# A change to a kernel

A Trainium2 kernel in raw Bass. Each change is traced through the code before it is run; then its result is given, and at the end why.

## The inputs

From the reference program:

~~~python
D_MODEL = 1024
BATCH = 1
SEQ = 512
DEPTH = 2
GRID_W = 64
CTX_LEN = 256
N_MIXERS = 4
MIX_CONV = 0
MIX_POOL = 1
MIX_MLA = 2
MIX_CHUNK = 3
BRANCH = D_MODEL
EPS = 1e-6
CONV_WIDTH = 31
POOL_WINDOWS = (2, 4, 8, 16)
POOL_GROUP = BRANCH // len(POOL_WINDOWS)
MLA_HEADS = D_MODEL // 128
MLA_NOPE = 128
MLA_ROPE = 64
MLA_V = 128
MLA_Q_RANK = 3 * D_MODEL // 8
MLA_KV_RANK = D_MODEL // 4
MLA_KVC = MLA_KV_RANK + MLA_ROPE
MLA_SCALE = (MLA_NOPE + MLA_ROPE) ** -0.5
ROPE_THETA = 10000.0
Q_BLOCK = 128
CHUNK = 128
CHUNK_GROUPS = 8
CHUNK_GC = BRANCH // CHUNK_GROUPS
N_MIXERS_2 = 2
FOURIER_GROUPS = 4
FOURIER_GROUP_DIM = D_MODEL // FOURIER_GROUPS
RET_HEADS = 4
RET_QK_DIM = D_MODEL // RET_HEADS
RET_V_DIM = 2 * RET_QK_DIM
RET_CHUNK = 128
ROPE_BASE = 10000.0
D_FF = -(-8 * D_MODEL // (3 * 256)) * 256
_drawn_inputs = setup_inputs
def setup_inputs(seed=0):
    out = dict(first_inputs(seed))
    for name, value in second_inputs(seed + 1).items():
        if name != "x":
            out[name + "_2"] = value
    return out
def setup_inputs(seed=0):
    import zlib
    import numpy as np
    out = dict(_drawn_inputs(seed))
    spreads = {}
    factors = {'norm_g': 3.66,
     'b_mod': 6.531,
     'cv_db': 8.0,
     'cv_ln_g': 8.0,
     'cv_ln_b': 24.666,
     'pl_scale': 6.11,
     'b_ada_2': 3.622,
     'norm_mix_g_2': 56.96,
     'norm_ffn_g_2': 7.585,
     'final_norm_g_2': 7.746,
     'b_ada_final_2': 4.284}
    for name, (base, spread) in spreads.items():
        noise = np.random.default_rng([zlib.crc32(name.encode()), seed]).standard_normal(out[name].shape)
        drawn = base * np.exp(spread * noise) if base else spread * noise
        out[name] = jnp.asarray(drawn.astype(out[name].dtype))
    for name, factor in factors.items():
        out[name] = (out[name] * factor).astype(out[name].dtype)
    return out
~~~

## The kernel

This version passes the check below. Parts that the changes do not touch are left out, as marked.

~~~python
from contextlib import ExitStack
import numpy as np
import concourse.bass as bass
from concourse import mybir
F32 = mybir.dt.float32
F32R = mybir.dt.float32r
ALU = mybir.AluOpType
ACT = mybir.ActivationFunctionType
P = 128
T = 512
D = 1024
DC = D // P
EPS = 1e-6
TAPS = 31
HALO = TAPS // 2
ROW = T + 2 * HALO
# ... lines 17 to 21 left out
DK = D // HEADS
DV = 2 * DK
# ... lines 24 to 27 left out
UNIT = 1024
# ... lines 29 to 31 left out
V_C = 0
V_BIAS = V_C + 2 * DC
V_GAIN = V_BIAS + MOD_COLS
V_DW = V_GAIN + 7 * DC
V_DB = V_DW + TAPS * DC
V_LNG = V_DB + DC
V_LNB = V_LNG + DC
# ... lines 39 to 45 stand in the diff
G_START = 4
FIRST_PLACES = 10
BY_VECTOR = 2
def due(j, first):
    upto = lambda j: 0 if j < first else min(j + 1, 2 * (j - first + 1))
    return range(upto(j - 1), upto(j))
def sums_before(m):
# ... lines 53 to 59 left out
def head_order(of):
    out = []
    for h in range(HEADS):
        out += [of("qk", h), of("v", h), of("sc", h)]
        if 0 < h < HEADS - 1:
            out.append(of("ro", h - 1))
        out += [of("g", h), of("av", h)]
    return out + [of("ro", HEADS - 2), of("ro", HEADS - 1)]
# ... lines 68 to 75 left out
R0, _ = starts(
    [("cv_ab", 16), ("cv_g", 8), ("cv_out", 8), ("pl_v", 8), ("pl_g", 8), ("pl_grp", 8), ("pl_out", 8),
     ("fr_1", 8), ("fr_2", 12), ("fr_out", 8)] + both_ffn(0, lambda n: 2 * n, 8)
    + head_order(lambda kind, h: (f"{kind}{h}", 8 if kind == "ro" else 4))
# ... lines 80 to 83 left out
Z0, _ = starts(
# ... lines 85 to 87 left out
ZH = Z0["q2"] - Z0["q1"]
# ... lines 89 to 95 left out
STATS = ["n0", "cv", "n1", "n2", "n3", "n4"] + [f"h{h}" for h in range(HEADS)] + ["n5", "n6"]
ST = {name: i for i, name in enumerate(STATS)}
# ... lines 98 to 103 left out
H0 = {n: DC * i for i, n in enumerate((0, 1, 3, 4, 5, 6))}
TW = T // 2 + 2
TAPS_FIRST = TAPS + 1 + 4 * TAPS
TAPS_LEFT = TAPS_FIRST + 2 * (TAPS - PE_TAPS)
def build_program(nc, t):
    with ExitStack() as ctx:
        sem = lambda name: ctx.enter_context(nc.semaphore(name))
        sb = lambda name, shape, dt=F32: ctx.enter_context(nc.sbuf_tensor(name, shape, dt))
        w_raw = sb("w_raw", [P, SLOTS, UNIT])
        w_hi = sb("w_hi", [P, SLOTS, UNIT], F32R)
        w_lo = sb("w_lo", [P, SLOTS, UNIT], F32R)
        x = sb("x", [P, DC, T])
        h_hi = sb("h_hi", [P, DC, T], F32R)
        h_lo = sb("h_lo", [P, DC, T], F32R)
        f_hi = sb("f_hi", [P, 8, T], F32R)
        sq = sb("sq", [P, T])
        ssum = sb("ssum", [P, T])
        diag = sb("diag", [P, T])
        rb = sb("rb", [P, T])
        ident = sb("ident", [P, P])
        ones = sb("ones", [P, P])
        vec = sb("vec", [P, V_COLS])
        c_1 = sb("c_1", [P, DC])
        c_2 = sb("c_2", [P, DC])
        mraw = sb("mraw", [P, MOD_COLS])
        mtmp = sb("mtmp", [P, SLOTS])
        mod = sb("mod", [P, MOD_COLS])
        aff = sb("aff", [P, DC])
        stdev = sb("stdev", [P, 4])
        rstd = sb("rstd", [P, 4])
        eps = sb("eps", [P, 1])
        spare = sb("spare", [P, 1])
        sign = sb("sign", [P, 2])
        sh = sb("sh", [P, DC, 2], F32R)
        sh_raw = sb("sh_raw", [P, 4 * GROUPS])
        sh_sum = sb("sh_sum", [P, 2 * GROUPS])
        def phase(*parts, above=8 * T):
            with ExitStack() as s:
                if above:
# ... lines 143 to 149 stand in the diff
            ("cv_acc", [P, DC, T], F32), ("cv_g", [P, DC, T], F32))
        _, m_buf, z_buf, s_buf, pl_v, pl_s, pl_cnt, pl_g = phase(
            ("under_pl", [P, SLOTS * UNIT], F32),
            ("m_buf", [P, 2, T], F32), ("z_buf", [P, 2, T], F32), ("s_buf", [P, 2, T], F32),
            ("pl_v", [P, 2, T + 2 * PAD], F32), ("pl_s", [P, 2, T + 2 * PAD], F32),
            ("pl_cnt", [P, len(WINDOWS), T], F32), ("pl_g", [P, DC, T], F32))
        first_place = lambda n: (
            mods_ring[:, n, :] if n < SLOTS else
            cv_acc[:].rearrange("p (s c) n -> p s (c n)", s=SLOTS)[:, n - SLOTS, :] if n < 2 * SLOTS else
            cv_y[:, (n - 2 * SLOTS + 2) * UNIT:(n - 2 * SLOTS + 3) * UNIT] if n < FIRST_PLACES else
# ... lines 160 to 162 left out
        _, _, fr_hi, fr_lo, ab_hi, ab_lo = phase(
# ... lines 164 to 166 left out
        yh, sg, _, rot, mask, qk_hi, qk_lo, v_hi, v_lo = phase(
# ... lines 168 to 170 left out
            ("v_hi", [P, 4, DV], F32R), ("v_lo", [P, 4, DV], F32R))
        table = lambda b: b[:].rearrange("p (s c) n -> p s (c n)", s=SLOTS)[:, :, 0:2 * TW]
        tab_hi, tab_lo = table(h_hi), table(h_lo)
        ps = lambda name: ctx.enter_context(nc.psum_tensor(name, [P, T], F32))
        bank = [ps(f"bank{b}") for b in range(SLOTS)]
        ps_stat, ps_bc = ps("ps_stat"), ps("ps_bc")
        fr_bank = bank + [ps_bc, ps_stat] + bank[2:]
        c_all = ctx.enter_context(nc.psum_tensor("c_all", [P, 2 * T], F32))
        raw_in = [sem(f"raw_in{s}") for s in range(SLOTS)]
        mods_in = [sem(f"mods_in{s}") for s in range(SLOTS)]
        first_in = [sem(f"first_in{n}") for n in range(FIRST_PLACES)]
        x_in = [sem(f"x_in{b}") for b in range(4)]
        vec_in, cnt_in, fr_in, rot_in, mask_in, y_out = (
            sem(n) for n in ("vec_in", "cnt_in", "fr_in", "rot_in", "mask_in", "y_out"))
        hi_done = sem("hi_done")
        lo_done = sem("lo_done")
        unit_used = sem("unit_used")
        tile_done = sem("tile_done")
        left = [sem(f"left_bank{b}") for b in range(SLOTS)]
        zeroed, const_ready, c_ready = sem("zeroed"), sem("const_ready"), sem("c_ready")
        msum_step, msum_copied = sem("msum_step"), sem("msum_copied")
        c_diag_ready, c_all_done = sem("c_diag_ready"), sem("c_all_done")
        first_sum, first_mod, x_sum = sem("first_sum"), sem("first_mod"), sem("x_sum")
        x_used, gain_ready = sem("x_used"), sem("gain_ready")
        rb_ready, xr_ready = sem("rb_ready"), sem("xr_ready")
        mod_step = sem("mod_step")
# ... lines 197 to 203 stand in the diff
            sem(n) for n in ("stat_done", "std_ready", "rstd_ready", "bc_done", "mean_done", "centered", "scaled"))
        m_ready, hh_ready, hl_ready = sem("m_ready"), sem("hh_ready"), sem("hl_ready")
        z_ready, zh_ready, zl_ready = sem("z_ready"), sem("zh_ready"), sem("zl_ready")
        halo_ready, y_ready, tap_done, ln_silu = sem("halo_ready"), sem("y_ready"), sem("tap_done"), sem("ln_silu")
# ... lines 208 to 213 stand in the diff
        def wait_unit(eng, name, n, i=0, per=SLOTS):
            eng.wait_ge(unit_used, per * i + (U0[name] + n + 1))
        def wait_left(eng, name, n, i=0, per=SLOTS):
            eng.wait_ge(left[n % SLOTS], (per // SLOTS) * i + ((R0[name] + n) // SLOTS + 1))
        def at(buf, i):
            return buf[:, i, :] if isinstance(i, int) else buf[:, bass.ds(i, 1), :].rearrange("p a n -> p (a n)")
        block = ctx.enter_context(nc.Block())
        @block.sync
        def _(sp):
            def four(name, a, first, width=UNIT, i=0, per_u=SLOTS, per_a=SLOTS, fresh=False):
                for s in range(SLOTS):
                    if not fresh:
                        sp.wait_ge(lo_done, per_u * i + (U0[name] + s + 1 - SLOTS))
                    src = a[bass.ds(per_a * i + (first + s), 1)].rearrange("a p n -> p (a n)")
                    sp.dma_start(w_raw[:, s, 0:width], src).then_inc(raw_in[s], 16)
# ... lines 229 to 231 left out
            def mods(g, i=0, per=1):
                for s in range(SLOTS):
                    if isinstance(g, int) and g == G_START:
                        sp.wait_ge(first_sum, FIRST_PLACES + s + 1)
                    else:
                        sp.wait_ge(msum_step, SLOTS * per * i + (SLOTS * (g - 1 - G_START) + s + 1))
                    src = t["w_mods"][bass.ds(SLOTS * per * i + (SLOTS * g + s), 1)].rearrange("a p n -> p (a n)")
                    sp.dma_start(mods_ring[:, s, :], src).then_inc(mods_in[s], 16)
            def first_blocks(a, b):
                for n in range(a, b):
                    if n >= FIRST_PLACES:
                        sp.wait_ge(first_sum, n - FIRST_PLACES + 1)
                    sp.dma_start(first_place(n), t["w_mods"][n]).then_inc(first_in[n % FIRST_PLACES], 16)
            sp.dma_start(vec[:], t["vectors"]).then_inc(vec_in, 16)
            for b in range(4):
                sp.dma_start(x[:, 2 * b:2 * b + 2, :], t["x_t"][:, 2 * b:2 * b + 2, :]).then_inc(x_in[b], 16)
            four("cv_ab", t["cv_ab"], 0, fresh=True)
            first_blocks(0, 2 * DC)
            four("cv_ab", t["cv_ab"], 0, i=1)
            mods(4)
# ... lines 252 to 257 stand in the diff
            four(later("cv_out", 0), t["cv_out"], 0)
            mods(6)
            four(later("cv_out", 1), t["cv_out"], SLOTS)
            mods(7)
            mods(8)
            mods(9)
            four(later("pl_v", 0), t["pl_v"], 0)
            sp.wait_ge(zl_ready, Z0["cv"] + DC)
            sp.dma_start(pl_cnt[:], t["pl_cnt"]).then_inc(cnt_in, 16)
            sp.dma_start(fr_raw, t["dft_feature"]).then_inc(fr_in, 16)
# ... lines 268 to 290 left out
            def ffn(layer, g):
                first_in = 0
                for p, n in enumerate(PARTS):
                    with sp.Fori(0, n // 2) as i:
# ... lines 295 to 301 left out
                    with sp.Fori(0, 2) as i:
# ... lines 303 to 310 left out
            def mask_load(h):
                sp.dma_start(mask[:], t["decay"][bass.ds(h, 1)].rearrange("a p n -> p (a n)")).then_inc(mask_in, 16)
            sp.wait_ge(zl_ready, Z0["f02"] + PARTS[2])
            sp.dma_start(rot[:], t["rotary"]).then_inc(rot_in, 16)
# ... lines 315 to 319 left out
            sp.wait_ge(zl_ready, Z0["p0"] + 4)
            mask_load(1)
            four("v1", t["ret"], 20)
            with sp.Fori(0, HEADS - 2) as h:
# ... lines 324 to 326 left out
                sp.wait_ge(zl_ready, ZH * h + (Z0["p1"] + 4))
# ... lines 328 to 330 left out
            for n in (HEADS - 2, HEADS - 1):
                four(f"ro{n}", t["ret"], 16 * n + 12)
            ffn(1, g)
            for c in range(DC):
                sp.wait_ge(out_ready, c + 1)
                sp.dma_start(t["y_t"][:, c, :], x[:, c, :]).then_inc(y_out, 16)
            sp.wait_ge(y_out, 16 * DC)
        @block.gpsimd
        def _(pool):
# ... lines 340 to 348 left out
            def lo_part(u, s):
                pool.wait_ge(hi_done, u + 1)
                pool.tensor_tensor(w_lo[:, s, :], w_raw[:, s, :], w_hi[:, s, :].bitcast(F32),
# ... lines 352 to 357 left out
            pool.wait_ge(hl_ready, DC)
            rows = cv_y[:].rearrange("p (c n) -> p c n", c=DC)
            pool.memset(rows[:, :, 0:HALO], 0.0)
            pool.memset(rows[:, :, HALO + T:ROW], 0.0).then_inc(halo_ready, 1)
# ... lines 362 to 413 left out
        def _(act):
            def refill(name, s, i=0, per=SLOTS):
                u = U0[name] + s + SLOTS
                if u >= N_UNITS:
                    return
                act.wait_ge(raw_in[u % SLOTS], 16 * (per // SLOTS) * i + 16 * (u // SLOTS + 1))
                act.wait_ge(unit_used, per * i + (u + 1 - SLOTS))
                act.activation(w_hi[:, u % SLOTS, :], w_raw[:, u % SLOTS, :], ACT.Copy).then_inc(hi_done, 1)
            def square(stat, c, src, i=0, per=0):
                if SS0[stat] + c:
                    act.wait_ge(sum_step, per * i + (SS0[stat] + c))
                if c == 0 and ST[stat]:
                    act.wait_ge(stat_done, i + ST[stat])
                act.activation(sq[:], src, ACT.Square).then_inc(sq_ready, 1)
            def load_table(function):
                act.activation(spare[:], eps[:], function)
            def std(stat, n):
                act.wait_ge(stat_done, stat + 1)
                act.wait_ge(const_ready, 1)
                act.activation(stdev[:], ps_stat[:, 0:4], ACT.Sqrt, bias=eps[:], scale=1.0 / n).then_inc(std_ready, 1)
            def norm(n):
                for c in range(DC):
                    act.wait_ge(m_ready, H0[n] + c + 1)
                    act.activation(h_hi[:, c, :], m_buf[:, c % 2, :], ACT.Identity,
                                   bias=mod[:, SHIFT[n] + c:SHIFT[n] + c + 1]).then_inc(hh_ready, 1)
            def hi(dst, q):
                act.activation(dst, z_buf[:, q, :], ACT.Copy).then_inc(zh_ready, 1)
# ... lines 441 to 479 left out
            def first_hi(u):
                act.wait_ge(raw_in[u], 16)
                act.activation(w_hi[:, u, :], w_raw[:, u, :], ACT.Copy).then_inc(hi_done, 1)
            def first_h(c):
                bias = mod[:, c:c + 1]
                if c < BY_VECTOR:
                    act.wait_ge(first_mod, 2 * c + 2)
                    act.wait_ge(m_ready, c + 1)
                    act.activation(h_hi[:, c, :], m_buf[:, c % 2, :], ACT.Identity, bias=bias).then_inc(hh_ready, 1)
# ... lines 489 to 492 left out
                act.wait_ge(hl_ready, max(c - 1, 1))
                act.activation(m[:], cv_g[:, c, :], ACT.Identity, bias=bias, scale=aff[:, c:c + 1]).then_inc(m_ready, 1)
                act.wait_ge(m_ready, c + 1)
                act.activation(h_hi[:, c, :], m[:], ACT.Copy).then_inc(hh_ready, 1)
# ... lines 497 to 507 left out
            def ab(i):
                for q in range(2):
# ... lines 510 to 512 left out
                    act.activation(cv_g[:, 2 * q, :], bank[2 * q][:], ACT.Copy).then_inc(left[2 * q], 1)
                    refill("cv_ab", 2 * q, i)
                    wait_unit(act, "cv_ab", 2 * q + 1, i)
                    act.activation(cv_g[:, 2 * q + 1, :], bank[2 * q + 1][:], ACT.Sigmoid).then_inc(left[2 * q + 1], 1)
# ... lines 517 to 528 left out
            def gate_tile(j):
                wait_unit(act, "cv_g", j)
                act.activation(cv_g[:, j, :], bank[j % SLOTS][:], ACT.Silu).then_inc(left[j % SLOTS], 1)
# ... lines 532 to 549 left out
            for c in range(DC + 1):
                if c in (2, 5):
                    gate_tile(SLOTS + 2 + c // 3)
                if c < DC:
                    act.wait_ge(scaled, c + 1)
# ... lines 555 to 562 left out
            for j in range(DC):
# ... lines 564 to 568 left out
                act.activation(pl_v[:, j % 2, PAD:PAD + T], bank[j % SLOTS][:], ACT.Copy).then_inc(left[j % SLOTS], 1)
# ... lines 570 to 572 left out
            for j in range(DC):
                wait_unit(act, "pl_g", j)
                act.activation(pl_g[:, j, :], bank[j % SLOTS][:], ACT.Silu).then_inc(left[j % SLOTS], 1)
# ... lines 576 to 590 left out
            act.wait_ge(rstd_ready, ST["n2"] + 1)
# ... lines 592 to 595 left out
            for k in range(GROUPS):
# ... lines 597 to 602 left out
                u = bank[3 * k % SLOTS]
# ... lines 604 to 611 left out
                n = bank[(3 * k + 1) % SLOTS]
# ... lines 613 to 619 left out
                refill("fr_2", k)
            out("fr_out", "n3")
            std(ST["n3"], D)
            norm(3)
            def ffn(layer, stat):
                for p, n in enumerate(PARTS):
                    name = f"in{layer}{p}"
                    with act.Fori(0, n // 2) as i:
                        for q in range(2):
                            wait_unit(act, name, 2 * q, i)
                            act.wait_ge(left[2 * q + 1], i + R0[name] // SLOTS)
                            act.activation(s_buf[:, q, :], bank[2 * q][:], ACT.Silu).then_inc(left[2 * q], 1)
                            refill(name, 2 * q, i)
# ... lines 633 to 635 left out
                            refill(name, 2 * q + 1, i)
                    out(f"out{layer}{p}", stat if p == len(PARTS) - 1 else None)
            ffn(0, "n4")
            std(ST["n4"], D)
            norm(4)
            def v_and_scores(h, n, first_refill):
                for s in range(first_refill if n else 3, 3):
                    refill(f"v{n}", s, h, UH)
                for j in range(4):
                    if j < 3:
                        act.wait_ge(v_done, 3 * h + (3 * n + j + 1))
                    else:
                        for s in range(first_refill, 3 if n == 0 else first_refill):
                            refill(f"v{n}", s, h, UH)
                        wait_unit(act, f"v{n}", 3, h, UH)
                    act.activation(v_hi[:, j, :], bank[j][:], ACT.Copy).then_inc(vh_ready, 1)
                refill(f"v{n}", 3, h, UH)
# ... lines 653 to 655 left out
            def gate_silu(name, s, h=0):
                wait_unit(act, name, s, h, UH)
                act.activation(sg[:, s, :], bank[s][:], ACT.Silu).then_inc(left[s], 1)
                refill(name, s, h, UH)
            def copy_result(h, n):
                for j in range(4):
                    act.wait_ge(tile_done, 8 * h + (TD_HEAD + 8 * n + 4 + j + 1))
                    act.activation(yh[:, j, :], bank[j][:], ACT.Copy).then_inc(left[j], 1)
# ... lines 664 to 667 left out
            for s in range(SLOTS):
                refill("qk0", s)
# ... lines 670 to 673 left out
            def middle(h, n):
# ... lines 675 to 677 left out
                refill(f"qk{n + 1}", 0, h, UH)
                head_squares(h, n)
                refill(f"qk{n + 1}", 1, h, UH)
                for half in range(2):
# ... lines 682 to 684 left out
                    if half == 0:
                        refill(f"qk{n + 1}", 2, h, UH)
                        std(h + ST[f"h{n}"], DV)
                        refill(f"qk{n + 1}", 3, h, UH)
                refill(f"v{n + 1}", 0, h, UH)
                refill(f"v{n + 1}", 1, h, UH)
# ... lines 691 to 694 left out
            middle(0, 0)
            with act.Fori(0, HEADS - 2) as h:
                for s in range(SLOTS):
                    refill("ro0", s, h, UH)
                middle(h, 1)
            h = HEADS - 1
# ... lines 701 to 714 stand in the diff
            for j in range(DC):
                wait_left(act, name, j)
                square("n5", j, x[:, j, :])
                if j % 2:
                    refill(name, j // 2)
            std(ST["n5"], D)
            norm(5)
            ffn(1, "n6")
            std(ST["n6"], D)
            for c in range(DC):
                act.wait_ge(m_ready, H0[6] + c + 1)
# ... lines 726 to 728 left out
        def _(v):
# ... lines 730 to 759 left out
            def scaled_lo(dst_hi, dst_lo, stat, chunks):
                for c in chunks:
# ... lines 762 to 764 left out
            def inverse(stat):
                v.wait_ge(std_ready, stat + 1)
                v.reciprocal(rstd[:], stdev[:]).then_inc(rstd_ready, 1)
            def norm(n, stat, lo=True):
                if STATS[stat] not in AHEAD:
                    prepare(n)
                inverse(stat)
                v.wait_ge(aff_ready, n)
                v.wait_ge(bc_done, SPREAD[STATS[stat]] + 1)
                for c in range(DC + 1):
                    if c < DC:
                        if c >= 2:
                            v.wait_ge(hl_ready if lo else out_ready, (H0[n] if lo else 0) + c - 1)
                        v.scalar_tensor_tensor(m_buf[:, c % 2, :], x[:, c, :], aff[:, c:c + 1], ps_bc[:],
                                               ALU.mult, ALU.mult).then_inc(m_ready, 1)
                    if c and lo:
                        v.wait_ge(hh_ready, H0[n] + c)
                        v.scalar_tensor_tensor(h_lo[:, c - 1, :], m_buf[:, (c - 1) % 2, :],
                                               mod[:, SHIFT[n] + c - 1:SHIFT[n] + c],
                                               h_hi[:, c - 1, :].bitcast(F32), ALU.add,
                                               ALU.subtract).then_inc(hl_ready, 1)
# ... lines 786 to 804 left out
            def z_free(z, i=0, per=0):
                if not isinstance(i, int) or per * i + z >= 2:
                    v.wait_ge(zl_ready, per * i + (z - 1))
            def lo(dst, hi, z, q, i=0, per=0):
                v.wait_ge(zh_ready, per * i + (z + 1))
                v.tensor_tensor(dst, z_buf[:, q, :], hi, ALU.subtract).then_inc(zl_ready, 1)
            def out(name, n, stat, per_unit=1, g=None, upto=2, ahead=None, first=0, shift=None):
                for j in range(DC):
                    if g is not None and j < upto:
# ... lines 814 to 820 stand in the diff
                        add_square(stat, j)
                    if ahead is not None:
                        if j == first and shift:
                            shift_lo(int(stat[1]), shift)
                        scaled_lo(*ahead, stat, due(j, first))
            def first_sums(c):
# ... lines 827 to 836 left out
            def first_lo(c):
                v.wait_ge(hh_ready, c + 1)
                h = h_hi[:, c, :].bitcast(F32)
                if c < BY_VECTOR:
                    v.scalar_tensor_tensor(h_lo[:, c, :], m_buf[:, c % 2, :], mod[:, c:c + 1], h, ALU.add,
                                           ALU.subtract).then_inc(hl_ready, 1)
                else:
                    v.tensor_tensor(h_lo[:, c, :], (ps_stat, ps_bc)[c % 2][:], h, ALU.subtract).then_inc(hl_ready, 1)
# ... lines 845 to 855 left out
            inverse(ST["n0"])
# ... lines 857 to 869 left out
            def first_tap(q, c, k, bias=True):
                y, weight = cv_y[:, c * ROW + k:c * ROW + k + T], vec[:, V_DW + DC * k + c:V_DW + DC * k + c + 1]
# ... lines 872 to 876 left out
            def later_tap(q, c, k, out=None):
                if isinstance(k, int):
                    y, weight = cv_y[:, c * ROW + k:c * ROW + k + T], vec[:, V_DW + DC * k + c:V_DW + DC * k + c + 1]
                else:
                    y, weight = cv_y[:, bass.ds(k + c * ROW, T)], vec[:, bass.ds(DC * k + (V_DW + c), 1)]
# ... lines 882 to 896 left out
            for chunks in DVE_CHUNKS[1:]:
                first = PE_TAPS if chunks == DVE_CHUNKS[-1] else 0
                last = TAPS - 1
                v.wait_ge(y_ready, chunks[-1] + 1)
                for q, c in enumerate(chunks):
                    v.wait_ge(tap_done, done + (q - 1 if done > TAPS + 1 else 0))
                    first_tap(q, c, first)
                with v.Fori(first + 1, last) as k:
                    for q, c in enumerate(chunks):
                        v.wait_ge(tap_done, 2 * k + (done + q + 1 - 2 * (first + 1)))
                        later_tap(q, c, k)
                for q, c in enumerate(chunks):
# ... lines 909 to 912 left out
            v.wait_ge(pe_taps, 1)
            for q, c in enumerate(DVE_CHUNKS[-1]):
                v.wait_ge(tap_done, done + q - 1)
                v.tensor_tensor(cv_acc[:, c, :], bank[q][:], cv_acc[:, c, :], ALU.add).then_inc(tap_done, 1)
# ... lines 917 to 932 left out
            for c in range(DC + 2):
                if c < DC:
                    v.tensor_tensor(cv_acc[:, c, :], cv_acc[:, c, :], ps_bc[:], ALU.mult).then_inc(scaled, 1)
# ... lines 936 to 953 left out
            v.wait_ge(hh_ready, 2 * DC)
            v.wait_ge(hl_ready, 2 * DC)
# ... lines 956 to 1006 left out
            v.wait_ge(rstd_ready, ST["n2"] + 1)
# ... lines 1008 to 1020 left out
            for k in range(GROUPS):
                v.wait_ge(tile_done, 8 + 3 * k + 3)
                wait_left(v, "fr_2", 3 * k)
                for q in range(2):
                    z_free(Z0["fr"] + 2 * k + q)
                    done = (z_ready, left[(3 * k + 2) % SLOTS])[q]
                    both_halves(q, bank[(3 * k + 2) % SLOTS]).then_inc(done, 1)
# ... lines 1028 to 1058 left out
            def rotary(half, h, n):
                b0, b1 = bank[2 * half], bank[2 * half + 1]
                z0 = Z0["qk0"] + 2 * half if n == 0 else Z0[f"{'qk'[half]}{n}"]
# ... lines 1062 to 1085 left out
            def head_rest(h, n):
                for j in range(4):
                    v.wait_ge(vh_ready, 4 * h + (4 * n + j + 1))
                    v.tensor_tensor(v_lo[:, j, :], bank[j][:], v_hi[:, j, :].bitcast(F32),
                                    ALU.subtract).then_inc(left[j], 1)
                v.wait_ge(mask_in, 16 * h + 16 * (n + 1))
                for j in range(5):
                    if j < 4:
                        v.wait_ge(tile_done, 8 * h + (TD_HEAD + 8 * n + j + 1))
                        z_free(Z0[f"p{n}"] + j, h, ZH)
                        v.tensor_tensor(z_buf[:, j % 2, :], bank[j][:], mask[:, (3 - j) * P:(3 - j) * P + T],
                                        ALU.mult).then_inc(left[j], 1)
                    if j:
                        m = j - 1
                        lo(f_lo[:, 4 + m, :], f_hi[:, 4 + m, :].bitcast(F32), Z0[f"p{n}"] + m, m % 2, h, ZH)
            def head_add(h, n, tiles=range(DC)):
                for j in tiles:
                    wait_unit(v, f"ro{n}", j // 2, h, UH)
                    v.scalar_tensor_tensor(x[:, j, :], bank[j % SLOTS][:], gate(4, j), x[:, j, :],
                                           ALU.mult, ALU.add).then_inc(left[j % SLOTS], 1)
# ... lines 1106 to 1114 left out
            def head_center(h, n):
                v.wait_ge(mean_done, h + (n + 2))
                for j in range(4):
                    v.scalar_tensor_tensor(yh[:, j, :], ps_bc[:], -1.0 / DV, yh[:, j, :],
# ... lines 1119 to 1122 left out
            def head_gate(h, n):
                for j in range(4):
                    wait_left(v, f"g{n}", j, h, RH)
                    v.tensor_tensor(yh[:, j, :], yh[:, j, :], sg[:, j, :], ALU.mult).then_inc(scaled, 1)
            def head_result(h, n, y_hi, y_lo):
                z0 = Z0[f"y{n}"]
                v.wait_ge(bc_done, h + (SPREAD[f"h{n}"] + 1))
                for j in range(5):
                    if j < 4:
                        v.wait_ge(scaled, 4 * h + (DC + 4 * n + j + 1))
# ... lines 1133 to 1142 left out
            def middle(h, n):
# ... lines 1144 to 1147 left out
                inverse(h + ST[f"h{n}"])
# ... lines 1149 to 1152 left out
            middle(0, 0)
            with v.Fori(0, HEADS - 2) as h:
                head_add(h, 0)
                middle(h, 1)
            h = HEADS - 1
            head_sum(0, h)
            head_center(0, h)
# ... lines 1160 to 1170 stand in the diff
            norm(6, ST["n6"], lo=False)
        @block.tensor
        def _(pe):
            def three(out, w_h, w_l, m_h, m_l, start, stop):
                pe.matmul(out, w_h, m_h, start=start, stop=False)
                pe.matmul(out, w_h, m_l, start=False, stop=False)
                return pe.matmul(out, w_l, m_h, start=False, stop=stop)
# ... lines 1178 to 1182 left out
                pe.wait_ge(lo_done, per * i + (U0[name] + n + 1))
            def tile(s, k, a_hi, a_lo, chunks, offset=0):
                w = slice((offset + k) * P, (offset + k + 1) * P)
                return three(bank[s][:], w_hi[:, s, w], w_lo[:, s, w], a_hi[:, k, :], a_lo[:, k, :],
                             k == 0, k == chunks - 1)
            def four_tiles(name, first, a_hi, a_lo, chunks=DC, i=0, ready=None, together=SLOTS, upto=None):
# ... lines 1189 to 1213 stand in the diff
            def columns(src, start, stop):
                for j in range(4):
                    last = pe.matmul(ps_stat[:, j:j + 1], src[:, j * P:(j + 1) * P], ones[:, 0:1],
                                     start=start and j == 0, stop=stop and j == 3)
                return last
            def stat(name, i=0, per=0):
# ... lines 1220 to 1227 left out
                keep_busy(BUSY["std"], ps_bc)
# ... lines 1229 to 1237 left out
            def out(name, a_hi, a_lo, ready, together=SLOTS):
                four_tiles(name, 0, a_hi, a_lo, ready=ready, together=together)
                four_tiles(name, SLOTS, a_hi, a_lo)
# ... lines 1241 to 1252 left out
            pe.wait_ge(vec_in, 16)
            keep_busy(BUSY["std"], bank[0])
            spread(ST["n0"])
            keep_busy(BUSY["first norm"], bank[0])
            four_tiles("cv_ab", 0, h_hi, h_lo, ready=h_part(0), upto=DC - 2)
            with pe.Fori(1, 4) as i:
# ... lines 1259 to 1269 stand in the diff
            pe.wait_ge(tap_done, TAPS_FIRST)
            for c in (0, 2, 3, 4, 5, 1, 6, 7):
                if c == 1:
                    pe.wait_ge(pool_tap, TAPS)
                if c >= 6:
                    pe.wait_ge(tap_done, TAPS_LEFT + c - 5)
                last = pe.matmul(bank[2][:], ones[:], cv_acc[:, c, :], start=c == 0, stop=c == DC - 1)
# ... lines 1277 to 1280 left out
            between = {5: lambda: pair_columns(0), 8: lambda: pair_columns(1), 11: lambda: pair_columns(2),
                       14: lambda: pair_columns(3), 19: lambda: spread(ST["cv"])}
            for s in range(SLOTS):
# ... lines 1284 to 1287 left out
                for k in range(DC):
                    last = tile(s, k, h_hi, h_lo, DC)
                    if k == DC - 1:
                        last.then_inc(unit_used, 1)
                    if DC * s + k + 1 in between:
                        between[DC * s + k + 1]()
            out("cv_out", f_hi, f_lo, z_part("cv"), together=2)
            stat("n1")
            spread(ST["n1"])
            keep_busy(BUSY["norm"], ps_stat)
            for name in ("pl_v", "pl_g"):
                for b in range(2):
                    four_tiles(name, SLOTS * b, h_hi, h_lo, ready=h_part(1) if (name, b) == ("pl_v", 0) else None)
# ... lines 1301 to 1303 left out
            for k in range(GROUPS):
                unit_ready("pl_grp", k)
                for d in range(2):
                    bank_ready("pl_grp", 2 * k + d)
                    for c in range(2):
                        w = slice(c * GD + d * P, c * GD + (d + 1) * P)
                        pe.wait_ge(zl_ready, Z0["pv"] + 2 * k + c + 1)
                        last = three(bank[(2 * k + d) % SLOTS][:], w_hi[:, k, w], w_lo[:, k, w],
                                     f_hi[:, 2 * k + c, :], f_lo[:, 2 * k + c, :], c == 0, c == 1)
                last.then_inc(unit_used, 1)
            out("pl_out", h_hi, h_lo, z_part("pg"), together=2)
            pe.wait_ge(fr_const_lo, 1)
            pe.wait_ge(sh_lo, SH[2])
            for cols, at_ in ((slice(0, P), ps_bc[:, 0:2 * GROUPS]), (slice(P, P + 1), ps_bc[0:1, 2 * GROUPS:4 * GROUPS])):
                for c in range(2):
                    m = pe.matmul(at_, fr_hi[:, c, cols], sh[:, c::2, :], start=c == 0, stop=False)
                    if cols.start == c == 0:
                        m.then_inc(unit_used, SLOTS)
                    last = pe.matmul(at_, fr_lo[:, c, cols], sh[:, c::2, :], start=False, stop=c == 1)
            last.then_inc(sh_done, 1)
            for k in range(DC):
                pe.wait_ge(xa_lo, XA0["n2"] + k + 1)
                gg, c = k % 4 // 2, k % 2
                for tok in range(4):
# ... lines 1328 to 1332 left out
                    if k == 4 and tok == 1:
                        pe.wait_ge(std_ready, ST["n2"] + 1)
                    cols = slice(tok * P, (tok + 1) * P)
# ... lines 1336 to 1343 left out
            for k in range(GROUPS):
# ... lines 1345 to 1347 left out
                for part in range(3):
                    n = 3 * k + part
                    bank_ready("fr_2", n)
                    rows = bank[n % SLOTS][0:1, 0:TW] if part == 1 else bank[n % SLOTS][:, 0:TW]
                    c = k * GD + (0, P, P)[part]
                    cols = slice(c, c + 1) if part == 1 else slice(c, c + P)
                    for s in range(4):
                        slot, at_ = (2 if part == 2 else 0) + s // 2, slice((s % 2) * TW, (s % 2 + 1) * TW)
# ... lines 1356 to 1358 left out
            out("fr_out", f_hi, f_lo, z_part("fr"), together=2)
            stat("n3")
            spread(ST["n3"])
            keep_busy(BUSY["norm"], ps_stat)
            def ffn(layer, n):
                for p, chunks in enumerate(PARTS):
                    name = f"in{layer}{p}"
                    if p == 0:
                        four_tiles(name, 0, h_hi, h_lo, ready=h_part(n))
                    with pe.Fori(1 if p == 0 else 0, chunks // 2) as i:
                        four_tiles(name, 0, h_hi, h_lo, i=i)
                    four_tiles(f"out{layer}{p}", 0, f_hi, f_lo, chunks, ready=z_part(f"f{layer}{p}"),
                               together=2)
                    four_tiles(f"out{layer}{p}", SLOTS, f_hi, f_lo, chunks)
            ffn(0, 3)
            stat("n4")
            spread(ST["n4"])
            keep_busy(BUSY["norm"], ps_stat)
            SSH = SS0["h1"] - SS0["h0"]
            def qk_units(h, n, units):
                for s in units:
# ... lines 1380 to 1383 left out
                    last.then_inc(unit_used, 1)
            def v_units(h, n, units):
                for u in units:
                    unit_ready(f"v{n}", u, h, UH)
                    for tok in range(4):
                        if u == 0:
                            bank_ready(f"v{n}", tok, h, RH)
                        for kk in range(2):
                            k, cols = 2 * u + kk, slice(tok * P, (tok + 1) * P)
                            last = three(bank[tok][:], h_hi[:, k, cols], h_lo[:, k, cols],
                                         w_hi[:, u, kk * DV:(kk + 1) * DV], w_lo[:, u, kk * DV:(kk + 1) * DV],
# ... lines 1395 to 1397 left out
                    last.then_inc(unit_used, 1)
            def first_v():
                for toks, units in (((0, 1), (0, 1)), ((0, 1), (2, 3)), ((2,), range(SLOTS)), ((3,), range(SLOTS))):
                    for tok in toks:
                        if units[0] == 0:
                            bank_ready("v0", tok)
                        for u in units:
                            if tok == 0:
                                unit_ready("v0", u)
                            for k in (2 * u, 2 * u + 1):
                                cols, w = slice(tok * P, (tok + 1) * P), slice(k % 2 * DV, (k % 2 + 1) * DV)
                                last = three(bank[tok][:], h_hi[:, k, cols], h_lo[:, k, cols], w_hi[:, u, w],
                                             w_lo[:, u, w], k == 0, k == DC - 1)
                            if tok == 3:
                                last.then_inc(unit_used, 1)
                        if tok < 3 and units[-1] == SLOTS - 1:
                            last.then_inc(v_done, 1)
            def scores(h, n):
                z = Z0["qk0"] + 4 if n == 0 else Z0[f"k{n}"] + 2
                pe.wait_ge(zl_ready, ZH * h + z)
                for j in range(4):
                    bank_ready(f"sc{n}", j, h, RH)
                    cols = slice(j * P, (j + 1) * P)
                    for c in range(2):
                        last = three(bank[j][:], qk_hi[:, 2 + c, cols], qk_lo[:, 2 + c, cols],
                                     qk_hi[:, c, :], qk_lo[:, c, :], c == 0, c == 1)
                    last.then_inc(tile_done, 1)
            def project_unit(h, n, u, y_hi, y_lo, tiles=(0, 1)):
                unit_ready(f"ro{n}", u, h, UH)
                for d in tiles:
                    bank_ready(f"ro{n}", 2 * u + d, h, RH)
                    for k in range(4):
                        w = slice((4 * d + k) * P, (4 * d + k + 1) * P)
                        last = three(bank[(2 * u + d) % SLOTS][:], w_hi[:, u, w], w_lo[:, u, w], y_hi[:, k, :],
# ... lines 1432 to 1437 stand in the diff
                    return three(bank[(2 * u + d) % SLOTS][:], w_hi[:, u, w], w_lo[:, u, w], y_hi[:, k, :],
                                 y_lo[:, k, :], k == 0, k == 3)
                for k in range(4):
                    pe.wait_ge(zl_ready, ZH * h + (Z0[f"y{n}"] + k + 1))
                    for u in range(2):
                        if k == 0:
                            unit_ready(f"ro{n}", u, h, UH)
                        for d in range(2):
                            if k == 0:
                                bank_ready(f"ro{n}", 2 * u + d, h, RH)
                            last = share(u, d, k)
                        if k == 3:
                            last.then_inc(unit_used, 1)
                for u in range(2, SLOTS):
                    project_unit(h, n, u, y_hi, y_lo)
            def gate(h, n, units=range(SLOTS)):
                for s in units:
# ... lines 1455 to 1458 left out
                    last.then_inc(unit_used, 1)
            def result(h, n):
                pe.wait_ge(zl_ready, ZH * h + (Z0[f"p{n}"] + 4))
                for j in range(4):
                    bank_ready(f"av{n}", j, h, RH)
                    cols = slice(j * P, (j + 1) * P)
                    for s in range(4):
                        last = three(bank[j][:], v_hi[:, s, cols], v_lo[:, s, cols], f_hi[:, 4 + s, :],
                                     f_lo[:, 4 + s, :], s == 0, s == 3)
                    last.then_inc(tile_done, 1)
            four_tiles("qk0", 0, h_hi, h_lo, ready=h_part(4))
            first_v()
            scores(0, 0)
            def middle(h, n):
# ... lines 1473 to 1479 left out
                spread(h + ST[f"h{n}"])
# ... lines 1481 to 1489 left out
            third = lambda u, tiles=(0, 1): project_unit(0, h - 1, u, f_hi, f_lo, tiles)
# ... lines 1491 to 1496 left out
            spread(ST[f"h{h}"])
            third(3)
            for u in range(SLOTS):
                if u == 0:
                    unit_ready(f"ro{h}", 0)
                    for k in range(4):
                        pe.wait_ge(zl_ready, Z0[f"y{h}"] + k + 1)
                        for d in range(2):
                            if k == 0:
                                bank_ready(f"ro{h}", d)
# ... lines 1507 to 1515 stand in the diff
            ffn(1, 5)
            stat("n6")
            spread(ST["n6"])
TD_HEAD = 8 + 3 * GROUPS
def tiles_of(w):
    k, n = w.shape
    return w.reshape(k // P, P, n // P, P).transpose(2, 1, 0, 3).reshape(n // P, P, k)
def columns(v):
    return v.reshape(-1, P).T
def layout(a):
    out = {}
    out["x_t"] = a["x"][0].T.reshape(DC, P, T).transpose(1, 0, 2)
    gains = [a["norm_g"][0], a["norm_g"][1], a["norm_mix_g_2"][0], a["norm_ffn_g_2"][0],
             a["norm_mix_g_2"][1], a["norm_ffn_g_2"][1], a["final_norm_g_2"]]
    biases = [a["b_mod"].reshape(-1), a["b_ada_2"].reshape(-1), a["b_ada_final_2"]]
    out["vectors"] = np.concatenate(
        [columns(v) for v in [a["c"][0], a["c_2"][0], *biases, *gains, a["cv_dw"][0].reshape(-1), a["cv_db"][0],
                              a["cv_ln_g"][0], a["cv_ln_b"][0], a["pl_scale"][0]]], axis=1)
    mods = [w for w in (*a["w_mod"], *a["w_ada_2"], a["w_ada_final_2"])]
    w = np.concatenate(mods, axis=1).T.reshape(-1, P, D)
    first = w[:2 * DC].reshape(2, DC, P, D).transpose(1, 0, 2, 3).reshape(-1, P, D)
    out["w_mods"] = np.concatenate([first, w[2 * DC:]])
    cv = tiles_of(a["cv_w_in"][0])
    out["cv_ab"] = cv[:2 * DC].reshape(2, DC, P, D).transpose(1, 0, 2, 3).reshape(2 * DC, P, D)
    out["cv_g"] = cv[2 * DC:]
    taps = a["cv_dw"][0][:PE_TAPS].reshape(PE_TAPS, DC, P)
# ... lines 1542 to 1548 stand in the diff
    out["pl_grp"] = a["pl_w_grp"][0].reshape(GROUPS, 2, P, GD).transpose(0, 2, 1, 3).reshape(GROUPS, P, 2 * GD)
    out["pl_out"] = tiles_of(a["pl_w_out"][0])
    order = np.concatenate([np.r_[g * GD:g * GD + P, g * GD + P, g * GD + GD - 1:g * GD + P:-1]
                            for g in range(GROUPS)])
    out["fr_out"] = tiles_of(a["w_fourier_out_2"][0][order])
    for layer in range(2):
        gate_up = tiles_of(a["w_ffn_in_2"][layer])
        out[f"ff_in{layer}"] = gate_up.reshape(2, FC, P, D).transpose(1, 0, 2, 3).reshape(2 * FC, P, D)
# ... lines 1557 to 1561 left out
    for h in range(HEADS):
        q, k = (tiles_of(w_in[:, o + h * DK:o + (h + 1) * DK]) for o in (0, HEADS * DK))
        v = w_in[:, 2 * HEADS * DK + h * DV:2 * HEADS * DK + (h + 1) * DV]
        v = v.reshape(4, 2, P, DV).transpose(0, 2, 1, 3).reshape(4, P, 2 * DV)
        g0 = 2 * HEADS * DK + HEADS * DV + h * DV
        o = tiles_of(w_out[h * DV:(h + 1) * DV])
        ret += [q, k, v, tiles_of(w_in[:, g0:g0 + DV]),
                o.reshape(4, 2, P, DV).transpose(0, 2, 1, 3).reshape(4, P, 2 * DV)]
    out["ret"] = np.concatenate(ret)
    return out
def tables():
# ... lines 1573 to 1577 left out
    out["dft_feature"] = (feature * ortho).reshape(2, P, GD).transpose(1, 0, 2)
    s, tt = np.arange(T)[:, None], np.arange(TW)[None, :]
    both = np.concatenate([np.cos(angle(s, tt, T)), np.sin(angle(s, tt, T))])
    out["dft_token"] = both.reshape(4, 2, P, TW).transpose(0, 2, 1, 3).reshape(4, P, 2 * TW)
# ... lines 1582 to 1594 left out
def kernel(**inputs):
# ... lines 1596 to 1604 left out
    return np.ascontiguousarray(y.transpose(1, 0, 2).reshape(D, T).T[None])
~~~

## The check

Each version is built for the chip and then run in the instruction-level simulator with its race detector on. The run must end, and the outputs must be finite and agree with the reference within bounds. A version can fail by a data race, a semaphore race, a deadlock, NaN or inf, wrong values, a read of memory that it has not written, or a refusal by the build. The simulator fills memory that was never written with NaN and refuses most reads of bytes that still belong to an earlier tile. The race detector takes semaphore waits and drains, with what follows from them, as order. Queue order serves between TensorE's matmuls and transposes, except in the row-tile case below; on another engine it does not order a compute instruction's write after an earlier compute instruction's read, whatever the distance. It also counts as data races, when nothing orders them, two engines on one PSUM bank and 32-partition quadrant, reads included; two matmuls from different row tiles of one tiling mode into one bank and quadrant; and two Pool instructions in which different Q7 cores both read or both write the same 16 partitions, the cores being counted from each operand's start partition. A wait on an engine's compute instruction covers its earlier compute instructions. Most reads of SBUF or PSUM bytes last written under another tensor's name are refused, padding included.

## Change 1, to the kernel above

~~~diff
--- before.py
+++ after.py
@@ -39,7 +39,8 @@
 V_POOL = V_LNB + DC
 V_COLS = V_POOL + DC
 DVE_CHUNKS = ((0,), (2, 3), (4, 5), (6, 7))
-PE_TAPS = 16
+PE_TAPS = 18
+TAPS_APART = 16
 ACT_TAPS = 13
 BUSY = {"std": 1, "norm": 2, "conv": 6, "squares": 3, "layer norm": 4, "first norm": 4}
 SHIFT = [3 * DC * n for n in range(7)]
@@ -143,7 +144,8 @@
                     s.enter_context(nc.sbuf_tensor(f"above_{parts[0][0]}", [P, above], F32))
                 return [s.enter_context(nc.sbuf_tensor(n, shape, dt)) for n, shape, dt in parts]
         f_lo, = phase(("f_lo", [P, 8, T], F32R), above=0)
-        cv_dg, = phase(("cv_dg", [P, 2, PE_TAPS, P], F32), above=0)
+        cv_dg, = phase(("cv_dg", [P, 2, TAPS_APART, P], F32), above=0)
+        dg_rest = sb("dg_rest", [P, 2, (PE_TAPS - TAPS_APART) * P])
         mods_ring, = phase(("mods_ring", [P, SLOTS, UNIT], F32))
         _, cv_y, cv_acc, cv_g = phase(
             ("under_cv", [P, SLOTS * UNIT], F32), ("cv_y", [P, DC * ROW], F32),
@@ -197,7 +199,7 @@
         sq_ready, sum_step, sq_used = sem("sq_ready"), sem("sum_step"), sem("sq_used")
         pair_sum = sem("pair_sum")
         pool_tap = sem("pool_tap")
-        dg_in, pe_taps = sem("dg_in"), sem("pe_taps")
+        dg_in, dg_rest_in, pe_taps = sem("dg_in"), sem("dg_rest_in"), sem("pe_taps")
         product_ready = sem("product_ready")
         v_done = sem("v_done")
         stat_done, std_ready, rstd_ready, bc_done, mean_done, centered, scaled = (
@@ -208,6 +210,7 @@
         win_step, fr_const, fr_const_lo, ab_ready, vh_ready, rot_step = (
             sem(n) for n in ("win_step", "fr_const", "fr_const_lo", "ab_ready", "vh_ready", "rot_step"))
         out_ready = sem("out_ready")
+        first_half = sem("first_half")
         aff_ready, xa_hi, xa_lo, xa_used = sem("aff_ready"), sem("xa_hi"), sem("xa_lo"), sem("xa_used")
         sh_hi, sh_lo, sh_done, sh_copied, sh_ready = (
             sem(n) for n in ("sh_hi", "sh_lo", "sh_done", "sh_copied", "sh_ready"))
@@ -252,6 +255,7 @@
             with sp.Fori(2, 4) as i:
                 four("cv_ab", t["cv_ab"], 0, i=i)
             sp.dma_start(cv_dg[:], t["cv_dg"]).then_inc(dg_in, 16)
+            sp.dma_start(dg_rest[:], t["cv_dg_rest"]).then_inc(dg_rest_in, 16)
             mods(5)
             for b in range(2):
                 four(later("cv_g", b), t["cv_g"], SLOTS * b)
@@ -701,14 +705,17 @@
             for s in range(SLOTS):
                 gate_silu(f"g{h}", s)
             copy_result(0, h)
+            load_table(ACT.Sqrt)
+            refill(f"ro{h - 1}", 0)
             head_squares(0, h)
-            refill(f"ro{h - 1}", 0)
+            std(ST[f"h{h}"], DV)
+            act.wait_ge(scaled, 4 * h + (DC + 3))
             refill(f"ro{h - 1}", 1)
-            std(ST[f"h{h}"], DV)
-            refill(f"ro{h - 1}", 2)
             for j in range(4):
                 act.wait_ge(z_ready, ZR0[f"y{h}"] + j + 1)
                 hi(v_hi[:, j, :], j % 2)
+                if j == 1:
+                    refill(f"ro{h - 1}", 2)
             refill(f"ro{h - 1}", 3)
             name = f"ro{HEADS - 1}"
             load_table(ACT.Sqrt)
@@ -814,7 +821,10 @@
                         sum_mods(g + j)
                     if ahead is not None and j == first and stat != "n2":
                         prepare(int(stat[1]))
-                    wait_unit(v, name, j // per_unit)
+                    if per_unit == 2 and j % 2 == 0:
+                        v.wait_ge(first_half, j // 2 + 1)
+                    else:
+                        wait_unit(v, name, j // per_unit)
                     v.scalar_tensor_tensor(x[:, j, :], bank[j % SLOTS][:], gate(n, j), x[:, j, :],
                                            ALU.mult, ALU.add).then_inc(left[j % SLOTS], 1)
                     if stat is not None and j < (DC if ahead else DC - 1):
@@ -1160,11 +1170,11 @@
             head_add(0, h - 1, (0, 1))
             head_sum_squares(0, h)
             head_add(0, h - 1, (2, 3))
+            inverse(ST[f"h{h}"])
             head_gate(0, h)
-            inverse(ST[f"h{h}"])
-            head_add(0, h - 1, (4, 5))
+            head_add(0, h - 1, (4,))
             head_result(0, h, v_hi, v_lo)
-            head_add(0, h - 1, (6, 7))
+            head_add(0, h - 1, (5, 6, 7))
             out(f"ro{h}", 4, "n5", per_unit=2)
             norm(5, ST["n5"])
             ffn(1, 5, "n6")
@@ -1189,25 +1199,31 @@
                 done = (upto or chunks // 2) if ready else 0
                 for s0 in range(0, SLOTS, together):
                     for k in range(done):
-                        ready(k)
+                        w = slice(k * P, (k + 1) * P)
+                        ready[0](k)
                         for s in range(s0, s0 + together):
                             if k == 0:
                                 unit_ready(name, first + s, i)
                                 bank_ready(name, first + s, i)
-                            tile(s, k, a_hi, a_lo, chunks)
+                            pe.matmul(bank[s][:], w_hi[:, s, w], a_hi[:, k, :], start=k == 0, stop=False)
+                            pe.matmul(bank[s][:], w_lo[:, s, w], a_hi[:, k, :], start=False, stop=False)
+                        ready[1](k)
+                        for s in range(s0, s0 + together):
+                            pe.matmul(bank[s][:], w_hi[:, s, w], a_lo[:, k, :], start=False, stop=k == chunks - 1)
                 for s in range(SLOTS):
                     if not ready:
                         unit_ready(name, first + s, i)
                         bank_ready(name, first + s, i)
                     for k in range(done, chunks):
                         if ready and s == 0:
-                            ready(k)
+                            ready[0](k)
+                            ready[1](k)
                         last = tile(s, k, a_hi, a_lo, chunks)
                     last.then_inc(unit_used, 1)
             def h_part(n):
-                return lambda k: pe.wait_ge(hl_ready, H0[n] + k + 1)
+                return (lambda k: pe.wait_ge(hh_ready, H0[n] + k + 1)), (lambda k: pe.wait_ge(hl_ready, H0[n] + k + 1))
             def z_part(name):
-                return lambda k: pe.wait_ge(zl_ready, Z0[name] + k + 1)
+                return (lambda k: pe.wait_ge(zh_ready, Z0[name] + k + 1)), (lambda k: pe.wait_ge(zl_ready, Z0[name] + k + 1))
             def keep_busy(n, out):
                 for _ in range(n):
                     pe.matmul(out[:], ones[:], vec[:, 0:T], start=True, stop=True)
@@ -1259,11 +1275,14 @@
                 four_tiles("cv_ab", 0, h_hi, h_lo, i=i)
             four_tiles("cv_g", 0, h_hi, h_lo)
             pe.wait_ge(dg_in, 16)
+            pe.wait_ge(dg_rest_in, 16)
             for q, c in enumerate(DVE_CHUNKS[-1]):
                 pe.wait_ge(y_ready, c + 1)
                 bank_ready("cv_g", SLOTS + q)
                 for k in range(PE_TAPS):
-                    last = pe.matmul(bank[q][:], cv_dg[:, q, k, :], cv_y[:, c * ROW + k:c * ROW + k + T],
+                    w = (cv_dg[:, q, k, :] if k < TAPS_APART else
+                         dg_rest[:, q, (k - TAPS_APART) * P:(k - TAPS_APART + 1) * P])
+                    last = pe.matmul(bank[q][:], w, cv_y[:, c * ROW + k:c * ROW + k + T],
                                      start=k == 0, stop=k == PE_TAPS - 1)
             last.then_inc(pe_taps, 1)
             bank_ready("cv_g", SLOTS + 2)
@@ -1432,6 +1451,7 @@
                                      y_lo[:, k, :], k == 0, k == 3)
                 if tiles[-1] == 1:
                     last.then_inc(unit_used, 1)
+                return last
             def project(h, n, y_hi, y_lo):
                 def share(u, d, k):
                     w = slice((4 * d + k) * P, (4 * d + k + 1) * P)
@@ -1507,9 +1527,11 @@
                             w = slice((4 * d + k) * P, (4 * d + k + 1) * P)
                             last = three(bank[d][:], w_hi[:, 0, w], w_lo[:, 0, w], v_hi[:, k, :], v_lo[:, k, :],
                                          k == 0, k == 3)
-                    last.then_inc(unit_used, 1)
+                            if k == 3:
+                                last.then_inc((first_half, unit_used)[d], 1)
                 else:
-                    project_unit(0, h, u, v_hi, v_lo)
+                    project_unit(0, h, u, v_hi, v_lo, (0,)).then_inc(first_half, 1)
+                    project_unit(0, h, u, v_hi, v_lo, (1,))
             stat("n5")
             spread(ST["n5"])
             keep_busy(BUSY["norm"], ps_stat)
@@ -1542,7 +1564,8 @@
     dg = np.zeros((P, 2, PE_TAPS, P), np.float32)
     for q, c in enumerate(DVE_CHUNKS[-1]):
         dg[np.arange(P), q, :, np.arange(P)] = taps[:, c].T
-    out["cv_dg"] = dg
+    out["cv_dg"] = dg[:, :, :TAPS_APART]
+    out["cv_dg_rest"] = dg[:, :, TAPS_APART:].reshape(P, 2, -1)
     out["cv_out"] = tiles_of(a["cv_w_out"][0])
     pl = tiles_of(a["pl_w_in"][0])
     out["pl_v"], out["pl_g"] = pl[:DC], pl[DC:]
~~~

### Trace

1. The diff, hunk by hunk.
 - `PE_TAPS` 16→18, new `TAPS_APART = 16`.
 - `cv_dg` takes TAPS_APART taps; new `dg_rest = sb(...)`, `[P, 2, 256]` F32, placed after the `f_lo` and `cv_dg` phases.
 - Semaphores `dg_rest_in` and `first_half`.
 - Sync: one DMA into `dg_rest` after the one into `cv_dg`.
 - ScalarE, last heads: table load, `std`, refills moved, a wait on `scaled`.
 - VectorE `out`: even tiles with `per_unit == 2` wait on `first_half`.
 - VectorE, last heads: `inverse` earlier, `head_add` of tiles 4 and 5..7 regrouped.
 - TensorE `four_tiles`: hi products wait on the hi semaphore, lo products on the lo one.
 - TensorE taps: 18 matmuls per chunk, the last two from `dg_rest`.
 - `project_unit` returns `last`; ro3 increments `first_half` after tile d=0.
 - `layout`: the diagonal array is split in two.

2. Space. Each of w_raw, w_hi, w_lo, x, h_hi, h_lo, f_hi is 16384 bytes per partition: 114688. sq, ssum, diag, rb: 8192, giving 122880. ident and ones: 1024, giving 123904. SHIFT steps by 24 columns over six full norms, plus 16 for the final shift and scale, so MOD_COLS is 160 and V_COLS is 16+160+56+248+32 = 512, or 2048 bytes: 125952. c_1 and c_2 (64), mraw and mod (1280), mtmp, aff, stdev, rstd, eps, spare, sign (96), sh, sh_raw, sh_sum (160): 127552. dg_rest is 2·256·4 = 2048: 129600. The convolution phase is 16384 (above) + 16384 + 8·542·4 = 17344 + 32768 = 82880, for 212480. The Trainium skill's SBUF page gives about 208 KiB usable, 212992 bytes. This phase fits, with a few hundred bytes left before small rounding. The fr and retention phases have sizes among the left-out lines, so their totals cannot be formed.

3. Where does `dg_rest` lie? `phase` opens `with ExitStack() as s:` and returns from inside it, so its tensors are released on return and their addresses become free again. The kernel relies on that: `above_...` pads 8·T floats = 16384 bytes so that later phases lie past `f_lo`, and `under_cv` pads over `mods_ring`. Call the first free byte after `sh_sum` B.
 - `f_lo` takes B..B+16384 and is released.
 - `cv_dg`, 2·16·128·4 = 16384 bytes, takes B..B+16384 and is released.
 - `dg_rest = sb(...)` goes through `ctx.enter_context` and stays allocated. The next free byte is B again, so it takes B..B+2048.
 - `mods_ring` and the later phases start their pad at B+2048, and so have their contents from B+18432.
 So `dg_rest` is clear of mods_ring, cv_y, cv_acc and cv_g, but it covers the first 2048 bytes of `cv_dg` and of `f_lo`. In `cv_dg` each tap is 512 bytes, so those bytes are q=0, k=0..3.

4. Is the overlap live? Sync issues:
 `sp.dma_start(cv_dg[:], t["cv_dg"]).then_inc(dg_in, 16)`
 `sp.dma_start(dg_rest[:], t["cv_dg_rest"]).then_inc(dg_rest_in, 16)`
 Nothing stands between them. The first writes B..B+16384 in each partition, the second B..B+2048. The DMA page says that two DMAs on one queue are not ordered in their writes, and that only a wait on the first one's completion semaphore orders them. The only waits on `dg_in` and `dg_rest_in` are TensorE's, after both were issued. These are two writes to the same bytes with no order.

5. If the writes happened to land in issue order, TensorE would then read `cv_dg[:, 0, 0, :]` for q=0, k=0. Its bytes were last written under the name `dg_rest`, and hold taps 16 and 17 of chunk 6. In the other order the read of `dg_rest[:, 0, ...]` at k=16 meets bytes of `cv_dg`. Either way the read is bad, but both follow the unordered writes.

6. Is `f_lo` hurt as well? `dg_rest` is read only in the tap loop, which runs before `out("cv_out", f_hi, f_lo, ...)`. Later f_lo writes take over the bytes under their own name. Their order against the tap reads is that of the old cv_dg, as `last.then_inc(pe_taps, 1)` covers all 36 matmuls and VectorE does `v.wait_ge(pe_taps, 1)`. No fault from this pair.

7. The layout split. `dg[:, :, 16:]` has shape (P, 2, 2, P), reshaped to (P, 2, 256). The matmul slice for k=16 is columns 0:128 and for k=17 is 128:256. Accumulation has start at k=0 and stop at k=17 in bank q. VectorE starts these chunks at `first = PE_TAPS` = 18 and loops k=19..29, with waits 2k + (done + q + 1 − 38): at k=19 that is done+q+1, consistent. `TAPS_LEFT` has the factor TAPS − PE_TAPS = 13. The counts agree.

8. `four_tiles` split. At k=0 `ready[0]` waits hh_ready or zh_ready, then `w_hi·a_hi` and `w_lo·a_hi` run. `unit_ready` waits lo_done, whose `lo_part` itself waits hi_done, so both weight parts exist. `ready[1]` then guards `a_lo`. For `h_part(0)` the loop covers six k, and the tail calls both waits at s==0. Each product is issued once; start only on the first, stop only on the last lo product. Sound.

9. `first_half`. In ro3, u=0: at k=3, d=0 increments first_half and d=1 increments unit_used. For u=1..3, `project_unit(..., (0,))` has `tiles[-1] == 0`, so no unit_used, and the returned matmul increments first_half; the `(1,)` call increments unit_used. VectorE tile j=6 waits first_half ≥ 4, which u=3 gives. Every read of bank (2u) follows its own last matmul.

10. ScalarE order with h=3: `scaled` ≥ 12+8+3 = 23. VectorE gives 8 in the convolution and 4 per head, so the third product of head 3 is the 23rd. Before it VectorE runs `inverse`, which needs `std`, and ScalarE does `std` before this wait. Does moving tile 5 past `head_result` close a cycle? ro3's tile 1 waits for bank 1, left by tile 5; `head_result` needs bc_done, from `spread` issued before ro3, and zh from ScalarE, whose refill(…, 2) waits unit 2 of ro2. That unit uses banks 0 and 1, left by tiles 0 and 1, already added. The TensorE lines around `third` are partly left out, but the printed ones show no cycle.

11. Weighing. Steps 8 to 10 close, and the space sum that can be formed holds. Step 3 puts permanent `dg_rest` at the address of the released `cv_dg`, and step 4 has two DMAs writing those bytes with nothing between. That is on every schedule and is met before the bad reads of step 5. The forecast is a data race at the second DMA; the refused read of foreign bytes comes second, and wrong taps behind it.

Verdict before the run: it fails with a data race (chance of passing: 8 in 100).

### Result

The version failed with a data race.

~~~text
RaceCondition: Single-core race (core 0)
WRITE(dg_rest) without proper synchronization with prior op WRITE(cv_dg) that updates dg_in to 16, but this WRITE only waited on dg_in >= 0. Both are SDMA packets (numbered per (queue, engine) ring, over the whole run, in the order their producers registered them): prior is packets on HWDGE queue of SP (qSPDynamicHW) engines 0,1,2,3,4,5,6,7,8,9,10,11,12,13,14,15 (#41 on engine 0); current is packets on HWDGE queue of SP (qSPDynamicHW) engines 0,1,2,3,4,5,6,7,8,9,10,11,12,13,14,15 (#42 on engine 0): same ring (engine 0), but no packet from #41 up to (not including) #42 carries DMB or WB, and a  [cut]
Prior Instruction I-144 :  SP DMACopy out=[dt.float32@cv_dg_set:[[4096, 128], [1, 4096]]] in=[dt.float32@cv_dg_in_set:[[4096, 128], [1, 4096]]] queue=qSPDynamicHW mode=Copy oob_is_err=True cce_op=AluOpType.bypass single_packet=False ant_dge_precooked=True  update:S[dg_in]+=16
Current Instruction I-145 :  SP DMACopy out=[dt.float32@dg_rest_set:[[512, 128], [1, 512]]] in=[dt.float32@cv_dg_rest_in_set:[[512, 128], [1, 512]]] queue=qSPDynamicHW mode=Copy oob_is_err=True cce_op=AluOpType.bypass single_packet=False ant_dge_precooked=True  update:S[dg_rest_in]+=16
~~~

## Trying a fix

Step 4 of the trace found this fault: I-144 writes `cv_dg` as packet #41 on engine 0, and I-145 writes `dg_rest` as #42, over the bytes step 3 places at one address. The repair must separate the addresses; an added wait would leave step 5's bad reads. The message is cut.

~~~diff
--- before.py
+++ after.py
@@ -144,7 +144,7 @@
                     s.enter_context(nc.sbuf_tensor(f"above_{parts[0][0]}", [P, above], F32))
                 return [s.enter_context(nc.sbuf_tensor(n, shape, dt)) for n, shape, dt in parts]
+        dg_rest = sb("dg_rest", [P, 2, (PE_TAPS - TAPS_APART) * P])
         f_lo, = phase(("f_lo", [P, 8, T], F32R), above=0)
         cv_dg, = phase(("cv_dg", [P, 2, TAPS_APART, P], F32), above=0)
-        dg_rest = sb("dg_rest", [P, 2, (PE_TAPS - TAPS_APART) * P])
         mods_ring, = phase(("mods_ring", [P, SLOTS, UNIT], F32))
         _, cv_y, cv_acc, cv_g = phase(
~~~

With `dg_rest` allocated first, it keeps B..B+2048, and `f_lo` and `cv_dg` take B+2048..B+18432, just below `mods_ring`. The later phases keep the addresses with which the failing version was built, so no space total grows. The two DMAs then share no bytes, and TensorE waits for both. What remains is a fault hidden behind the early stop: the last heads' new order on ScalarE and VectorE, where some TensorE lines are left out. That risk is moderate. Chance of passing: 82 in 100.

The patched version passed the check.

The pass confirms that the move to the front removes the shared bytes and that no second fault that the check can see hid behind the stop; the patched version was not run on a chip. It cures the fault: both loads stay, no wait is added, and the change gives up nothing. The forecast's doubt about the last heads rested on left-out TensorE lines; the whole version passed, and no hunk was run alone.

## Why change 1 failed

The rule comes from the code: `phase` closes its own `with ExitStack() as s:` on return, while `sb` allocates through the outer `ctx`, so a permanent buffer made after a phase takes the address that the phase has just released.

A chip would be harmed as well. The Trainium skill's DMA page says that two DMAs on one queue are not ordered in their writes, and with either order one buffer's weights are overwritten before TensorE reads both. In the kernel before the change, `cv_dg` alone held the 16 taps, and no second load of taps stood beside its own.

The trace in hindsight. Steps 3 and 4 decided it. One detail is false, in step 5: the bytes of `cv_dg[:, 0, 0, :]` "hold taps 16 and 17 of chunk 6". One tap is 128 floats, 512 bytes, so they hold tap 16 only; tap 17 lies over k=1. In step 8, "stop only on the last lo product" is wrong if it means the product with `a_lo`: `done` stays below `chunks` in every printed call, so the `stop` of the split loop is never true, and the stop falls on `w_lo·a_hi`, the third product in `three`. That does not change the finding of step 8. The space sum of step 2 recounts to 212480, and the build accepted the kernel. Step 5's second fault, the foreign read, was not reached in the failing version, and the patched version does not have it. Its passing run settles, for the simulator, the doubts closed in steps 8 to 10; step 10 rested partly on left-out TensorE lines.

To carry over. When a permanent buffer is added to a kernel whose phase helper releases its tensors on return, work out its address: allocated after a phase, it starts at the address where that phase started, over its pad or its first tensors, and each pair that lives at the same time must be checked.
